# A change to a kernel

A Trainium2 kernel in raw Bass. Each change is traced through the code before it is run; then its result is given, and at the end why.

## The inputs

From the reference program:

~~~python
D_MODEL = 1024
BATCH = 1
SEQ = 512
DEPTH = 2
GRID_W = 64
CTX_LEN = 256
HEAD_DIM = 64
N_GROUPS = 4
GROUP_WIDTH = D_MODEL // N_GROUPS
MIX_WIDTH = N_GROUPS * GROUP_WIDTH
N_HEADS = GROUP_WIDTH // HEAD_DIM
N_KV_HEADS = N_HEADS // 2
KV_WIDTH = N_KV_HEADS * HEAD_DIM
WIN = 128
BLOCK = 128
NA_ROWS = 8
NA_COLS = 16
HGRN_CHUNK = 64
D_FF = 256 * ((8 * D_MODEL // 3 + 255) // 256)
CONV_W = 3
ROPE_BASE = 10000.0
ALPHA = (2 * DEPTH) ** 0.25
BETA = (8 * DEPTH) ** -0.25
EPS = 1e-6
IN_SPLIT = (GROUP_WIDTH, KV_WIDTH, KV_WIDTH,
            GROUP_WIDTH, KV_WIDTH, KV_WIDTH,
            GROUP_WIDTH, GROUP_WIDTH, GROUP_WIDTH, GROUP_WIDTH, GROUP_WIDTH,
            GROUP_WIDTH, GROUP_WIDTH, GROUP_WIDTH)
IN_WIDTH = sum(IN_SPLIT)
kernel_name = 'hybrid_parallel_groups_dit_block'
_drawn_inputs = setup_inputs
def setup_inputs(seed: int = 0) -> dict:
    key = jax.random.key(seed)
    ks = jax.random.split(key, 19)
    f32 = jnp.float32
    nrm = lambda k, shape, s: jax.random.normal(k, shape, f32) * s
    return {
        'x': nrm(ks[0], (BATCH, SEQ, D_MODEL), 1.0),
        'c': nrm(ks[1], (BATCH, D_MODEL), 1.0),
        'ctx': nrm(ks[2], (BATCH, CTX_LEN, D_MODEL), 1.0),
        'c_ctx': nrm(ks[3], (D_MODEL,), 1.0),
        'w_mod': nrm(ks[4], (DEPTH, D_MODEL, 6 * D_MODEL), 0.5 * D_MODEL ** -0.5),
        'b_mod': nrm(ks[5], (DEPTH, 6 * D_MODEL), 0.02),
        'w_in': nrm(ks[6], (DEPTH, D_MODEL, IN_WIDTH), D_MODEL ** -0.5),
        'w_out': nrm(ks[7], (DEPTH, MIX_WIDTH, D_MODEL), BETA * MIX_WIDTH ** -0.5),
        'ln_g': 1.0 + nrm(ks[8], (DEPTH, 2, D_MODEL), 0.02),
        'ln_b': nrm(ks[9], (DEPTH, 2, D_MODEL), 0.02),
        'attn_sink': nrm(ks[10], (DEPTH, N_HEADS), 1.0),
        'qk_norm': 1.0 + nrm(ks[11], (DEPTH, 2, HEAD_DIM), 0.02),
        'hgrn_lb_logits': nrm(ks[12], (2, DEPTH, GROUP_WIDTH), 1.0),
        'hgrn_onorm': 1.0 + nrm(ks[13], (DEPTH, GROUP_WIDTH), 0.02),
        'na_rpb': nrm(ks[14], (DEPTH, N_HEADS, 2 * NA_ROWS - 1, 2 * NA_COLS - 1), 0.1),
        'ffn_w_up': nrm(ks[15], (DEPTH, D_MODEL, 2 * D_FF), D_MODEL ** -0.5),
        'ffn_conv_w': nrm(ks[16], (DEPTH, CONV_W, 2 * D_FF), CONV_W ** -0.5),
        'ffn_conv_b': nrm(ks[17], (DEPTH, 2 * D_FF), 0.02),
        'ffn_w_down': nrm(ks[18], (DEPTH, D_FF, D_MODEL), BETA * D_FF ** -0.5),
    }
def setup_inputs(seed=0):
    import zlib
    import numpy as np
    out = dict(_drawn_inputs(seed))
    spreads = {}
    factors = {'ctx': 6.257,
     'c_ctx': 2.754,
     'b_mod': 5.721,
     'attn_sink': 64.0,
     'qk_norm': 8.0,
     'hgrn_lb_logits': 8.0,
     'hgrn_onorm': 47.695,
     'na_rpb': 64.0,
     'ffn_conv_b': 8.0}
    for name, (base, spread) in spreads.items():
        noise = np.random.default_rng([zlib.crc32(name.encode()), seed]).standard_normal(out[name].shape)
        drawn = base * np.exp(spread * noise) if base else spread * noise
        out[name] = jnp.asarray(drawn.astype(out[name].dtype))
    for name, factor in factors.items():
        out[name] = (out[name] * factor).astype(out[name].dtype)
    return out
~~~

## The kernel

This version passes the check below. Parts that the changes do not touch are left out, as marked.

~~~python
import concourse.bass as bass
from concourse import mybir
from contextlib import ExitStack
import math
D_MODEL, SEQ, CTX, DEPTH = 1024, 512, 256, 2
P = 128
KT = D_MODEL // P
TOK = SEQ + CTX
NLT, NCT = SEQ // P, CTX // P
NT = NLT + NCT
HEADS, HD = 4, 64
D_FF = 256 * ((8 * D_MODEL // 3 + 255) // 256)
FT = D_FF // P
ALPHA = (2 * DEPTH) ** 0.25
EPS = 1e-6
SCALE = HD ** -0.5
NEG = -1e30
LEVELS = 7
GRID_W, NA_ROWS, NA_COLS = 64, 8, 16
BIAS_ROWS = 2 * NA_ROWS - 2
SLOT = 2048
RING = 3
QE_DVE = 2
KDN = 4
DN_GROUPS = -(-FT // KDN)
QA, KVA, QB, KVB, QC, IC, FCF, FCB, GC, QD, KD, VD = range(12)
IN_ORDER = (QC, GC, IC, FCF, FCB, QA, KVA, QB, KVB, QD, KD, VD)
FEATURE = (QC, FCF, FCB, QD, KD)
LATENT_ONLY = (QA, QB, QC, GC, QD)
OWN_SLOTS = 9
MOD_FIRST = 8
def weight_stream():
    s = [("mod", 0, i, 0) for i in range(MOD_FIRST)]
    for l in range(DEPTH):
        extra = list(range(MOD_FIRST, 24)) if l == 0 else []
        for n, i in enumerate(IN_ORDER):
            s.append(("in", l, i, 0))
            for _ in range(2):
                if extra:
                    s.append(("mod", 0, extra.pop(0), 0))
        assert not extra
        s += [("out", l, n, g) for n in range(2) for g in range(KT // KDN)]
        nxt = list(range(24)) if l + 1 < DEPTH else []
        for j in range(FT):
            s.append(("up", l, j, 0))
            for _ in range(2 if j < 2 else 1):
                if nxt:
                    s.append(("mod", l + 1, nxt.pop(0), 0))
        assert not nxt
        s += [("down", l, n, g) for n in range(2) for g in range(DN_GROUPS)]
    return s
STREAM = weight_stream()
SLOT_AT = {key: n for n, key in enumerate(STREAM)}
def hybrid_backbone(nc, weights, x, ctx_in, consts, masks, params, bias_d, ln_rows, out):
    f32, u8 = mybir.dt.float32, mybir.dt.uint8
    ALU, ACT, AX = mybir.AluOpType, mybir.ActivationFunctionType, mybir.AxisListType.X
    stack = ExitStack()
    def sb(name, cols, dt=f32):
        return stack.enter_context(nc.sbuf_tensor(name, [P, cols], dt))
    def sem(name):
        return stack.enter_context(nc.semaphore(name))
    with stack:
        H = sb("H", NT * D_MODEL)
        X = sb("X", KT * TOK)
        U = sb("U", 21504)
        W = sb("W", 9984)
        WR = sb("WR", RING * SLOT)
        CN = sb("CN", 1024)
        MK = sb("MK", 2 * LEVELS * 64, u8)
        PR = sb("PR", 1312)
        MOD = sb("MOD", DEPTH * 96)
        SC = sb("SC", 104)
        ST = sb("ST", 4 * 32 + 64 + 64)
        PS = [stack.enter_context(nc.psum_tensor(f"PS{i}", [P, 1024], f32)) for i in range(4)]
        def bank(n, cols=512):
            return PS[n // 2][:, (n % 2) * 512:(n % 2) * 512 + cols]
        h3 = H[:, :].rearrange("p (t d) -> p t d", t=NT)
        x3 = X[:, :].rearrange("p (k t) -> p k t", k=KT)
        def uview(at, blocks, cols):
            return U[:, at:at + blocks * cols].rearrange("p (b c) -> p b c", b=blocks)
        cq, ci = uview(0, 2, TOK), uview(1536, NT, 256)
        cz = [uview(4608, 2, TOK), uview(3072, 2, TOK)]
        cg = uview(6144, NT, 256)
        qT = {"A": uview(7680, 2, TOK), "B": uview(11520, 2, TOK), "D": uview(15360, 2, TOK)}
        kT = {"A": uview(9216, 2, TOK), "B": uview(13056, 2, TOK), "D": uview(16896, 4, TOK)}
        vv = {"A": uview(10752, NT, 128), "B": uview(14592, NT, 128), "D": uview(19968, NT, 256)}
        biasv = U[:, 0:HEADS * BIAS_ROWS * 64].rearrange("p (h e) -> p h e", h=HEADS)
        g3 = uview(0, FT, TOK)
        ident = CN[:, 0:128]
        cosv = CN[:, 128:384].rearrange("p (t d) -> p t d", t=NLT)
        sinv = CN[:, 384:640].rearrange("p (t d) -> p t d", t=NLT)
        amask = CN[:, 640:1024]
        mk4 = MK[:, :].rearrange("p (d m t) -> p d m t", d=2, m=LEVELS)
        cvec = PR[:, 0:16]
        bmod = PR[:, 16:112].rearrange("p (l j) -> p l j", l=DEPTH)
        convp = PR[:, 112:464].rearrange("p (l w j) -> p l w j", l=DEPTH, w=4)
        lbl = PR[:, 464:472].rearrange("p (l e) -> p l e", l=DEPTH)
        qkn = PR[:, 472:728].rearrange("p (l w d) -> p l w d", l=DEPTH, w=2)
        onorm = PR[:, 728:1240].rearrange("p (l c) -> p l c", l=DEPTH)
        sinkv = PR[:, 1240:1248].rearrange("p (l h) -> p l h", l=DEPTH)
# ... lines 101 to 116 left out
        EX = [W[:, i * 1152:(i + 1) * 1152].rearrange("p (e t) -> p e t", e=9) for i in range(2)]
        QE = [W[:, 2304 + i * 1024:2304 + (i + 1) * 1024] for i in range(2)]
        QL = [q[:, P:].rearrange("p (m h t) -> p m h t", m=LEVELS, h=2) for q in QE]
        KE = [W[:, 4352 + i * 1024:4352 + (i + 1) * 1024].rearrange("p (e t) -> p e t", e=8) for i in range(2)]
        YB = [W[:, 6400 + i * 256:6400 + (i + 1) * 256] for i in range(2)]
        QK = [W[:, 6912 + i * 128:6912 + (i + 1) * 128] for i in range(2)]
        KB = [W[:, 7424 + i * 128:7424 + (i + 1) * 128] for i in range(4)]
        CB = [W[:, 7936 + i * 128:7936 + (i + 1) * 128] for i in range(2)]
        AT = [[W[:, 8192 + (2 * d + i) * 256:8192 + (2 * d + i + 1) * 256].rearrange("p (h t) -> p h t", h=2)
               for i in range(2)] for d in range(2)]
        SS = W[:, 9216:9728].rearrange("p (d b v) -> p d b v", d=2, b=2)
        KDT = [W[:, 9728 + i * 128:9728 + (i + 1) * 128] for i in range(2)]
        osq = W[:, 0:1536]
        PB = [W[:, i * 768:(i + 1) * 768] for i in range(3)]
        PT = [W[:, 2304 + i * 768:2304 + (i + 1) * 768] for i in range(2)]
        OB = [W[:, 3840 + i * 256:3840 + (i + 1) * 256] for i in range(2)]
# ... lines 133 to 138 left out
        DEC = ST[:, 216:220]
        at = [W[:, i * 768:(i + 1) * 768] for i in range(2)]
# ... lines 141 to 208 left out
        hid_ready = sem("hid_ready")
        zeroed = sem("zeroed")
        mac_done = sem("mac_done")
        padded = sem("padded")
        def has_ctx(l):
            return l + 1 < DEPTH
        def tiles(l):
            return NT if has_ctx(l) else NLT
# ... lines 217 to 319 left out
        LAG = 2
# ... lines 321 to 389 left out
        def ga_before(m):
            return sum(4 if has_ctx(l) else 2 for l, _ in res[:m])
        def ro_parts(n):
            return sum(4 if has_ctx(l) else 2 for l in range(n))
        def flat_end(l):
            return [o for o in flat if o.a.l <= l][-1].done
# ... lines 396 to 418 left out
        def wait_all(eng, *pairs):
            for s, v in pairs:
                if v > 0:
                    eng.wait_ge(s, v)
        def att_end(l):
            return len([a for a in atts if a.l <= l])
        def unit_end(l):
            us = [u for u in units if u.l <= l]
            return len(us), sum(u.out for u in us), sum(u.state for u in us)
        def mods_done(l):
            return 24 * (l + 1)
        def later_queries(eng, u, hh):
            rows = slice(64 * hh, 64 * hh + 64)
            for m in range(LEVELS):
                later = lambda a: a.rearrange("p (n f t) -> p n f t", f=2, t=P >> (m + 1))[:, :, 1 - u.d, :]
                ins = eng.tensor_tensor(QL[u.g % 2][rows, m, hh, :].rearrange("p (n t) -> p n t", t=P >> (m + 1)),
                                        later(EX[u.g % 2][rows, 1 + m, :]),
                                        later(cq[rows, u.b, u.t * P:(u.t + 1) * P]), ALU.mult)
            return ins
        block = stack.enter_context(nc.Block())
        @block.sync
        def _(sp):
            for dst, src in ((PR[:, 0:1248], params), (CN[:, :], consts), (W[:, 0:2 * LEVELS * 64], masks)):
                sp.dma_start(dst, src).then_inc(consts_in, 16)
            sp.dma_start(h3[:, 0:NLT, :], x.rearrange("(t p) d -> p t d", p=P)).then_inc(h_in, 16)
            sp.dma_start(h3[:, NLT:NT, :], ctx_in.rearrange("(t p) d -> p t d", p=P)).then_inc(h_in, 16)
            for n, key in enumerate(STREAM):
                if n >= RING:
                    sp.wait_ge(*release[STREAM[n - RING]])
                half = key[0] == "down" and key[3] == DN_GROUPS - 1 and FT % KDN
                cols = (FT % KDN) * 512 if half else SLOT
                sp.dma_start(ring[:, n % RING, 0:cols], weights[n, :, 0:cols]).then_inc(w_arrived[n % RING], 16)
        @block.tensor
        def _(pe):
            def slot(key):
                n = SLOT_AT[key]
                pe.wait_ge(w_arrived[n % RING], 16 * (n // RING + 1))
                return ring[:, n % RING, :]
            def mod_products(wk, b):
                for jj in range(2):
                    for k in range(KT):
                        mm = pe.matmul(bank(b)[:, 2 * jj:2 * jj + 2], wk[:, k, jj * P:(jj + 1) * P], scv[:, k, :],
                                       start=(k == 0), stop=(k == KT - 1))
                mm.then_inc(mod_sum, 1)
            def mod_sums(mac, out4):
                pe.wait_ge(mac_done, mac)
                for jj in range(2):
                    for v in range(2):
                        mm = pe.matmul(out4[:, 2 * jj + v:2 * jj + v + 1], macc[:, mac % 2, v, jj * P:(jj + 1) * P], ones,
                                       start=True, stop=True)
                mm.then_inc(mod_sum, 1)
# ... lines 470 to 540 left out
            def hgrn(l):
                us = units_of[l]
                wait_all(pe, (mod_done, own_of[l][-1].after[1]), (qk_in, max(j.r for j in jobs_of[l] if j.rope) + 1))
                def score_maps(u):
                    par = u.g % 2
                    pe.wait_ge(qe, u.no + 1)
                    pe.wait_ge(ke, u.g + 1)
                    if u.no >= 2:
                        pe.wait_ge(atd, u.no - 1)
                    pe.wait_ge(zeroed, l + 1)
                    for m in range(LEVELS):
                        mm = pe.matmul(PS[1 + u.no % 2][:, m * P:(m + 1) * P], KE[par][:, m, :],
                                       QL[par][:, m, :, :].rearrange("p h t -> p (h t)"), start=True, stop=True)
                    mm.then_inc(maps, 1)
                def turn_keys(u):
                    pe.wait_ge(ke, u.g + 1)
                    if u.ns >= 1:
                        pe.wait_ge(s_new, u.ns)
                    pe.transpose(bank(6)[:, 0:P], KE[u.g % 2][:, 7, :], ident).then_inc(kdt, 1)
                def outputs(u):
                    vslice = ci[:, u.t, u.b * P:(u.b + 1) * P]
                    if u.out:
                        ob = bank(7)
                        pe.wait_ge(atd, u.no + 1)
                        if u.no >= 1:
                            pe.wait_ge(o_out, u.no)
                        if u.step >= 1:
                            prev = [w for w in us if w.d == u.d and w.b == u.b and w.step == u.step - 1][0]
                            pe.wait_ge(s_new, prev.ns + 1)
                        pe.matmul(ob[:, P:P + 2], QK[u.g % 2], sel, start=True, stop=True)
                        for hh in range(2):
                            oh = ob[:, hh * 64:(hh + 1) * 64]
                            pe.matmul(oh, QE[u.g % 2][:, 0:P], SS[:, u.d, u.b, hh * 64:(hh + 1) * 64],
                                      start=True, stop=False)
                            mm = pe.matmul(oh, AT[u.d][u.no % 2][:, hh, :], vslice[:, hh * 64:(hh + 1) * 64],
                                           start=False, stop=True)
                        mm.then_inc(o_sum, 1)
                    if u.state:
                        pe.wait_ge(kd_in, u.ns + 1)
                        pe.matmul(bank(6)[:, 0:P], KDT[u.ns % 2], vslice, start=True, stop=True).then_inc(kv_sum, 1)
                for i in range(len(us) + 1):
                    if i < len(us) and us[i].out:
                        score_maps(us[i])
                    if i >= 1:
                        outputs(us[i - 1])
                    if i < len(us) and us[i].state:
                        turn_keys(us[i])
                    projections(l, beside[l, i])
                pe.wait_ge(ro_out, l + 1)
                pe.wait_ge(job_act, jobs_of[l][-1].after[0])
                n = 0
                for b in range(2):
                    for lo, hi in ((0, NLT), (NLT, tiles(l))):
                        if hi > lo:
                            for t in range(lo, hi):
                                mm = pe.transpose(bank(n)[:, (t - lo) * P:(t - lo + 1) * P],
                                                  cz[0][:, b, t * P:(t + 1) * P], ident)
                            mm.then_inc(ro_tp, 1)
                            n += 1
# ... lines 600 to 631 left out
                def values(a):
                    if a.h == 0 and a.quad - atts_of[l][0].quad >= 2:
                        pe.wait_ge(o_norm, a.quad - 1)
                    last = a.p_items[-1]
                    wait_all(pe, (pt_act, last.done[0]), (pt_dve, last.done[1]))
                    ob = bank(6 + a.quad % 2)[:, a.h * 64:(a.h + 1) * 64]
                    vc = slice(a.h * 64, a.h * 64 + 64) if a.grp == "D" else slice((a.h // 2) * 64, (a.h // 2) * 64 + 64)
                    for i, kt in enumerate(a.keys):
                        mm = pe.matmul(ob, PT[a.g % 2][:, i * P:(i + 1) * P], vv[a.grp][:, kt, vc],
                                       start=(i == 0), stop=(i == len(a.keys) - 1))
                    mm.then_inc(o_pv, 1)
# ... lines 643 to 672 left out
                def product(job, t, wk, k):
                    return pe.matmul(bank((job + 4) % 8), src[:, k, t * P:(t + 1) * P], wk[:, k % KDN, :],
                                     start=(k == 0), stop=(k == total - 1))
                def first_use(job):
                    if 4 <= job < 8:
                        pe.wait_ge(ga_in, ga_before(m + 1))
                    if job >= 8:
                        pe.wait_ge(acc_read, base + job - 8 + 1)
                def weights_of(n, g):
                    return slot(("out" if i == 0 else "down", l, n, g)).rearrange("p (k c) -> p k c", k=KDN)
# ... lines 683 to 717 left out
                    mm.then_inc(up_sum, 1)
            for l in range(DEPTH):
                transposes(2 * l)
                projections(l, own_of[l])
                hgrn(l)
                attention(l)
                spread_gates(2 * l)
                residual_products(2 * l)
                pe.wait_ge(acc_read, 2 * tiles_before[2 * l + 1])
                transposes(2 * l + 1)
                ffn_up(l)
                spread_gates(2 * l + 1)
                residual_products(2 * l + 1)
                pe.wait_ge(acc_read, 2 * tiles_before[2 * l + 2])
        @block.scalar
        def _(act):
            steps = [0]
            def step(ins):
                steps[0] += 1
                ins.then_inc(act_step, 1)
                act.wait_ge(act_step, steps[0])
            act.wait_ge(consts_in, 48)
            act.activation(SC[:, 0:16], cvec, ACT.Silu).then_inc(sc_ready, 1)
            act.wait_ge(dve_step, 2)
            act.activation(cexp[:, 8:16], cexp[:, 0:8], ACT.Exp).then_inc(e_lb, 1)
            def modulate_latent(m):
                l, j0, _ = stages[m]
                act.wait_ge(mod_done, MOD_FIRST if m == 0 else mods_done(l))
                for k in range(KT):
                    act.wait_ge(tp_lat, KT * m + k + 1)
                    act.activation(x3[:, k, 0:SEQ], bank(k % 2), ACT.Identity, bias=mod3[:, l, j0 + k, 0:1],
                                   scale=mod3[:, l, j0 + 8 + k, 0:1]).then_inc(x_lat, 1)
            def take_projections(l, js):
                dest = {QC: lambda a: cq[:, a, :], FCF: lambda a: cz[0][:, a, :], FCB: lambda a: cz[1][:, a, :],
                        QD: lambda a: qT["D"][:, a, :]}
                tok_dest = {IC: ci, GC: cg, VD: vv["D"]}
                for j in js:
                    if j.kind != "mod":
                        act.wait_ge(job_sum, j.sum)
                        ps3 = bank(j.bank).rearrange("p (i c) -> p i c", i=2)
                        if j.slot == KD:
                            lo, hi = (0, SEQ) if j.b == 0 else (SEQ, TOK)
                            act.wait_ge(padded, l + 1)
                            for hh in range(2):
                                rows = slice(64 * hh, 64 * hh + 64)
                                ins = act.activation(kT["D"][rows, 2 * j.a + hh, lo:hi], bank(j.bank)[rows, 0:hi - lo], ACT.Copy)
                        elif j.kind == "feat":
                            lo, hi = (0, SEQ) if j.b == 0 else (SEQ, TOK)
                            func, sc = {QC: (ACT.Silu, 1.0), FCF: (ACT.Exp, -1.0), FCB: (ACT.Exp, -1.0)}.get(
                                j.slot, (ACT.Copy, 1.0))
                            ins = act.activation(dest[j.slot](j.a)[:, lo:hi], bank(j.bank)[:, 0:hi - lo], func, scale=sc)
                        elif j.rope:
                            if j.slot in (KVA, KVB):
                                v = vv["A" if j.slot == KVA else "B"]
                                act.activation(v[:, 2 * j.a:2 * j.a + 2, :], ps3[:, :, P:], ACT.Copy)
                            if j.r >= 3:
                                act.wait_ge(roped, j.r - 2)
                            ins = act.activation(raw[:, j.r % 3, :], bank(j.bank), ACT.Copy)
                        else:
                            ins = act.activation(tok_dest[j.slot][:, 2 * j.a:2 * j.a + 2, :], ps3,
                                                 ACT.Silu if j.slot == GC else ACT.Copy)
                        ins.then_inc(job_act, 1)
                    for q in j.turns:
                        act.wait_ge(rot_tp, q.r + 1)
                        grp = "A" if q.slot in (QA, KVA) else "B"
                        tb = bank(6 + q.r % 2)
                        cols = slice(q.a * 256, q.a * 256 + 256)
                        if q.slot in (QA, QB):
                            ins = act.activation(qT[grp][:, :, cols], tb.rearrange("p (g t) -> p g t", g=2), ACT.Copy)
                        else:
                            act.wait_ge(padded, l + 1)
                            for hh in range(2):
                                rows = slice(64 * hh, 64 * hh + 64)
                                ins = act.activation(kT[grp][rows, hh, cols], tb[rows, 0:256], ACT.Copy)
                        ins.then_inc(qk_in, 1)
            def hgrn(l):
                us = units_of[l]
                for i in range(-3, len(us)):
                    if 0 <= i + 3 < len(us):
                        u = us[i + 3]
                        act.wait_ge(yk, u.g + 1)
                        act.activation(YB[u.g % 2], YB[u.g % 2], ACT.Ln).then_inc(lnr, 1)
                    if 0 <= i + 2 < len(us):
                        u = us[i + 2]
                        last = (P - 1, 0)[u.d]
                        act.wait_ge(subs, u.g + 1)
                        if u.g >= 2:
                            act.wait_ge(ke, u.g - 1)
                        if u.g >= 2 and units[u.g - 2].out:
                            act.wait_ge(qe, units[u.g - 2].no + 1)
                        if u.ns >= 4:
                            act.wait_ge(s_new, u.ns - 3)
                        E = EX[u.g % 2]
                        if u.out:
                            step(act.activation(E[:, 1:8, :], E[:, 1:8, :], ACT.Abs))
                        act.activation(E[:, 0, :], CB[u.g % 2], ACT.Exp)
                        act.activation(DEC[:, u.g % 4:u.g % 4 + 1], CB[u.g % 2][:, last:last + 1], ACT.Exp)
                        lo = 1 if u.out else 8
                        act.activation(E[:, lo:9, :], E[:, lo:9, :], ACT.Exp, scale=-1.0).then_inc(expd, 1)
                    if i >= 0 and us[i].state:
                        u = us[i]
                        act.wait_ge(kdt, u.ns + 1)
                        if u.ns >= 2:
                            act.wait_ge(kv_sum, u.ns - 1)
                        act.activation(KDT[u.ns % 2], bank(6)[:, 0:P], ACT.Copy).then_inc(kd_in, 1)
                    take_projections(l, beside.get((l, i), []))
                take_projections(l, beside[l, len(us)])
                n = 0
                for b in range(2):
                    for lo, hi in ((0, NLT), (NLT, tiles(l))):
                        if hi > lo:
                            act.wait_ge(ro_tp, ro_parts(l) + n + 1)
                            act.activation(x3[:, 4 + b, lo * P:hi * P], bank(n)[:, 0:(hi - lo) * P],
                                           ACT.Copy).then_inc(ro_in, 1)
                            n += 1
                act.dma_start(biasv, bias_d[l]).then_inc(bias_in, 16)
            def attention(l):
                au = atts_of[l]
                for i in range(len(au) + LAG + 3):
                    if i < len(au):
                        a = au[i]
                        sbk, pb = PS[a.g % 2], PB[a.g % 3]
                        nl = (a.hi - a.lo) * P
                        s4 = stat[:, a.quad % 4]
                        act.wait_ge(mx, a.g + 1)
                        if i >= 3:
                            act.wait_ge(p_tp, au[i - 3].p_items[-1].index + 1)
                        negm = s4[:, 3, a.h:a.h + 1]
                        if a.grp == "A":
                            act.activation(s4[:, 6, a.h:a.h + 1], sinkv[:, l, a.h:a.h + 1], ACT.Exp, bias=negm)
                        if nl and a.grp != "B":
                            act.activation(pb[:, 0:nl], pb[:, 0:nl], ACT.Exp, bias=negm,
                                           accum_out=s4[:, 4, a.h:a.h + 1])
                            act.activation(pb[:, nl:nl + CTX], sbk[:, 512:768], ACT.Exp, bias=negm, scale=SCALE,
                                           accum_out=s4[:, 5, a.h:a.h + 1]).then_inc(ex, 1)
                        else:
                            act.activation(pb[:, 0:nl + CTX], sbk[:, 512 - nl:768], ACT.Exp, bias=negm, scale=SCALE,
                                           accum_out=s4[:, 4, a.h:a.h + 1]).then_inc(ex, 1)
                    for o in items_at[l, i]:
                        if o.eng != "act":
                            continue
                        act.wait_ge(p_tp, o.index + 1)
                        tb = bank(4 + o.n % 2)
                        if o.kind == "p":
                            if o.a.g - au[0].g >= 2:
                                act.wait_ge(o_pv, o.a.g - 1)
                            act.activation(PT[o.a.g % 2][:, o.lo * P:o.hi * P], tb[:, 0:(o.hi - o.lo) * P],
                                           ACT.Copy).then_inc(pt_act, 1)
                        else:
                            k0 = {"A": 0, "B": 2, "D": 6}[o.a.grp]
                            act.activation(x3[:, k0:k0 + 2, o.a.t * P:(o.a.t + 1) * P],
                                           tb[:, 0:256].rearrange("p (k t) -> p k t", k=2),
                                           ACT.Copy).then_inc(pt_act, 1)
            def gates(m):
                l, i = res[m]
                base = ga_before(m)
                n = 0
                for v in range(2 if has_ctx(l) else 1):
                    for hf in range(2):
                        act.wait_ge(ga_sum, base + n + 1)
                        if n == 0:
                            act.dma_start(lnp, ln_rows[2 * l + i].partition_broadcast(P)).then_inc(ln_in, 16)
                        act.activation(gav[:, v, hf * 512:(hf + 1) * 512], bank(2 * v + hf), ACT.Copy).then_inc(ga_in, 1)
                        n += 1
            def ffn(l):
                n = TOK if has_ctx(l) else SEQ
                def gate(j):
                    jg = FT * l + j
                    act.wait_ge(conv_done, 2 * jg + 1)
                    if jg >= 2:
                        act.wait_ge(hid_ready, jg - 1)
                    act.activation(sl[jg % 2][:, 0:n], at[jg % 2][:, 0:n], ACT.Silu).then_inc(gate_ready, 1)
# ... lines 890 to 917 left out
        def _(dve):
            steps = [0]
            def mark(ins):
                steps[0] += 1
                ins.then_inc(dve_step, 1)
            def step(ins):
                mark(ins)
                dve.wait_ge(dve_step, steps[0])
# ... lines 926 to 964 left out
            def mod_out(l, i, src):
                b = bmod[:, l, 2 * i:2 * i + 2].unsqueeze(2).broadcast_to([P, 2, 2])
                o = mod3[:, l, 2 * i:2 * i + 2, :]
                s3 = src[:, 0:4].rearrange("p (j v) -> p j v", j=2)
                if 4 <= i < 8 or 16 <= i < 20:
                    step(dve.tensor_tensor(o, s3, b, ALU.add))
                    dve.tensor_scalar(o, o, 1.0, None, ALU.add).then_inc(mod_done, 1)
                else:
                    dve.tensor_tensor(o, s3, b, ALU.add).then_inc(mod_done, 1)
# ... lines 974 to 976 left out
            def modulate_context(m):
                l, j0, with_ctx = stages[m]
                if with_ctx:
                    for k in range(KT):
                        if k == 0:
                            dve.wait_ge(mod_done, MOD_FIRST if m == 0 else mods_done(l))
                        dve.wait_ge(tp_ctx, ctx_before[m] + k + 1)
                        dve.tensor_scalar(x3[:, k, SEQ:TOK], bank(2 + k % 2, 256), mod3[:, l, j0 + 8 + k, 1:2],
                                          mod3[:, l, j0 + k, 1:2], ALU.mult, ALU.add).then_inc(x_ctx, 1)
# ... lines 986 to 1033 left out
                for i in range(2):
                    t = 2 * j.a + i
                    s = rw[:, i * 256:i * 256 + heads * HD]
                    o = ro[:, i * 256:i * 256 + heads * HD]
                    a_ = ra[:, i * 256:i * 256 + heads * HD]
                    b_ = rb[:, i * 256:i * 256 + heads * HD]
                    mark(dve.tensor_tensor(a_.rearrange("p (h d) -> p h d", d=HD), s.rearrange("p (h d) -> p h d", d=HD),
                                           cosv[:, t, :].unsqueeze(1).broadcast_to([P, heads, HD]), ALU.mult))
                    s5 = s.rearrange("p (h a f d) -> p h a f d", a=2, f=2, d=HD // 4)
                    b5 = b_.rearrange("p (h a f d) -> p h a f d", a=2, f=2, d=HD // 4)
                    t5 = sinv[:, t, :].rearrange("p (a f d) -> p a f d", a=2, f=2)
                    for f in range(2):
                        ins = dve.tensor_tensor(b5[:, :, :, f, :], s5[:, :, :, 1 - f, :],
                                                t5[:, :, f, :].unsqueeze(1).broadcast_to([P, heads, 2, HD // 4]), ALU.mult)
                        mark(ins)
                dve.wait_ge(dve_step, steps[0])
                v4 = lambda w: w.rearrange("p (i c) -> p i c", i=2)[:, :, 0:heads * HD]
                dve.tensor_tensor(v4(ro), v4(ra), v4(rb), ALU.add).then_inc(roped, 1)
            def project(l):
                mods = [j for j in own_of[l] if j.kind == "mod"]
                for j in own_of[l]:
                    if j.kind != "mod" and j.first:
                        for q in mods[:2]:
                            mod_macs(q.key, q.mac)
                        mods = mods[2:]
                    if j.kind == "mod":
                        dve.wait_ge(mod_sum, MOD_FIRST + j.mac)
                        mod_out(0, j.slot, bank(5))
                    elif j.is_e:
                        lo, hi = (0, SEQ) if j.b == 0 else (SEQ, TOK)
                        d = 0 if j.slot == FCF else 1
                        z = cz[d][:, j.a, lo:hi]
                        e = 2 * d + j.a
                        dve.wait_ge(job_act, j.after[0])
                        step(dve.tensor_scalar(z, z, 1.0, None, ALU.add))
                        step(dve.reciprocal(z, z))
                        dve.tensor_scalar(z, z, oml4[:, l, e:e + 1], lb4[:, l, e:e + 1], ALU.mult,
                                          ALU.add).then_inc(e_in, 1)
                    elif j.rope:
                        rotate(j)
            def hgrn(l):
                us = units_of[l]
                dve.wait_ge(rot_tp, max(j.r for j in jobs_of[l] if j.rope) + 1)
                step(dve.memset(W[:, 2304:4352], 0.0))
                dve.memset(W[:, 8192:9728], 0.0).then_inc(zeroed, 1)
                dve.wait_ge(zeroed, l + 1)
                for i in range(-2, len(us) + 1):
                    if 0 <= i + 2 < len(us):
                        u = us[i + 2]
                        E, cb, ln = EX[u.g % 2], CB[u.g % 2], YB[u.g % 2]
                        dve.wait_ge(lnr, u.g + 1)
                        if u.g >= 2:
                            dve.wait_ge(expd, u.g - 1)
                            dve.wait_ge(ke, u.g - 1)
                            dve.wait_ge(subs, u.g)
                            if units[u.g - 2].out:
                                dve.wait_ge(qe, units[u.g - 2].no + 1)
                        r = slice(None, None, 1 - 2 * u.d)
                        step(dve.tensor_tensor_scan(cb[:, r], ln[:, 0:P][:, r], ln[:, P:2 * P][:, r], 0.0, ALU.add, ALU.add))
                        if u.out:
                            for m in range(LEVELS):
                                half = P >> (m + 1)
                                ref = half - 1 + u.d
                                c3 = cb.rearrange("p (n w) -> p n w", w=2 * half)
                                dve.tensor_tensor(E[:, 1 + m, :].rearrange("p (n w) -> p n w", w=2 * half), c3,
                                                  c3[:, :, ref:ref + 1].broadcast_to([P, P // (2 * half), 2 * half]),
                                                  ALU.subtract)
                        last = (P - 1, 0)[u.d]
                        dve.tensor_tensor(E[:, 8, :], cb, cb[:, last:last + 1].broadcast_to([P, P]),
                                          ALU.subtract).then_inc(subs, 1)
                    if 0 <= i + 1 < len(us) and us[i + 1].out:
                        u = us[i + 1]
                        dve.wait_ge(expd, u.g + 1)
                        if u.no >= 2:
                            dve.wait_ge(o_sum, u.no - 1)
                        dve.tensor_tensor(QE[u.g % 2][:, 0:P], EX[u.g % 2][:, 0, :], cq[:, u.b, u.t * P:(u.t + 1) * P],
                                          ALU.mult)
                        for hh in range(QE_DVE):
                            ins = later_queries(dve, u, hh)
                        ins.then_inc(qe, 1)
                    if 0 <= i < len(us) and us[i].out:
                        u = us[i]
                        if u.no >= 2:
                            dve.wait_ge(o_sum, u.no - 1)
                        dve.wait_ge(maps, u.no + 1)
                        maps4 = PS[1 + u.no % 2][:, 0:LEVELS * P].rearrange("p (m h c) -> p m h c", m=LEVELS, h=2)
                        for m in range(LEVELS):
                            w = P >> (m + 1)
                            dst = AT[u.d][u.no % 2].rearrange("p h (n f t) -> p h n f t", f=2, t=w)[:, :, :, 1 - u.d, :]
                            src = maps4[:, m, :, :].rearrange("p h (n t) -> p h n t", t=w)
                            msk = mk4[:, u.d, m, :].rearrange("p (n t) -> p n t", t=w).unsqueeze(1)
                            ins = dve.copy_predicated(dst, msk.broadcast_to([P, 2, 64 // w, w]), src)
                            if m < LEVELS - 1:
                                step(ins)
                        ins.then_inc(atd, 1)
                        dve.wait_ge(atd, u.no + 1)
                    if i >= 1:
                        u = us[i - 1]
                        if u.out:
                            dve.wait_ge(o_sum, u.no + 1)
                            o = cz[0][:, u.b, u.t * P:(u.t + 1) * P]
                            ob = bank(7)
                            if u.no:
                                dve.wait_ge(o_out, u.no)
                            base = ob[:, 0:P]
                            if u.d == 1:
                                step(dve.tensor_tensor(o, base, o, ALU.add))
                                base = o
                            for hh in range(2):
                                c = slice(64 * hh, 64 * hh + 64)
                                ins = dve.scalar_tensor_tensor(o[:, c], ci[:, u.t, u.b * P + 64 * hh:u.b * P + 64 * hh + 64],
                                                               ob[:, P + hh:P + hh + 1], base[:, c], ALU.mult, ALU.add)
                            ins.then_inc(o_out, 1)
                        if u.state:
                            dve.wait_ge(kv_sum, u.ns + 1)
                            if u.ns >= 1:
                                dve.wait_ge(s_new, u.ns)
                            for hh in range(2):
                                rows, cols = slice(64 * hh, 64 * hh + 64), slice(64 * hh, 64 * hh + 64)
                                s = SS[rows, u.d, u.b, cols]
                                ins = dve.scalar_tensor_tensor(s, s, DEC[rows, u.g % 4:u.g % 4 + 1], bank(6)[rows, cols],
                                                               ALU.mult, ALU.add)
                            ins.then_inc(s_new, 1)
                nt = tiles(l)
                dve.wait_ge(o_out, unit_end(l)[1])
                o3 = cz[0][:, :, 0:nt * P]
                n = 2 * nt * 2
                step(dve.tensor_tensor(osq[:, 0:n * HD].rearrange("p (b c) -> p b c", b=2), o3, o3, ALU.mult))
                dve.tensor_reduce(ross[:, 0:n], osq[:, 0:n * HD].rearrange("p (n d) -> p n d", d=HD), AX,
                                  ALU.add).then_inc(ro_sq, 1)
                dve.wait_ge(ro_rstd, l + 1)
                for b in range(2):
                    ob3 = cz[0][:, b, 0:nt * P].rearrange("p (n d) -> p n d", d=HD)
                    rr = ross[:, b * 2 * nt:(b + 1) * 2 * nt].unsqueeze(2).broadcast_to([P, 2 * nt, HD])
                    ins = dve.tensor_tensor(ob3, ob3, rr, ALU.mult)
                    mark(ins) if b == 0 else step(ins)
                for b in range(2):
                    obt = cz[0][:, b, 0:nt * P].rearrange("p (t c) -> p t c", c=P)
                    on = onorm[:, l, b * P:(b + 1) * P].unsqueeze(1).broadcast_to([P, nt, P])
                    ins = dve.tensor_tensor(obt, obt, on, ALU.mult)
                    mark(ins) if b == 0 else step(ins)
                for b in range(2):
                    obt = cz[0][:, b, 0:nt * P].rearrange("p (t c) -> p t c", c=P)
                    ins = dve.tensor_tensor(obt, obt, cg[:, 0:nt, b * P:(b + 1) * P], ALU.mult)
                ins.then_inc(ro_out, 1)
            def attention(l):
                au = atts_of[l]
                for i in range(len(au) + LAG + 3):
                    if i < len(au):
                        a = au[i]
                        sbk, pb = PS[a.g % 2], PB[a.g % 3]
                        nl = (a.hi - a.lo) * P
                        s4 = stat[:, a.quad % 4]
                        m1, m2, m3, negm = [s4[:, w, a.h:a.h + 1] for w in range(4)]
                        sink = sinkv[:, l, a.h:a.h + 1]
# ... lines 1189 to 1246 left out
                def normalise(t):
                    b = bnb[:, (tb + t) % 3, :]
                    dve.wait_ge(rstd_ready, tb + t + 1)
                    step(dve.scalar_tensor_tensor(h3[:, t, :], h3[:, t, :], b[:, 12:13], lnp[:, 0:1024], ALU.subtract,
                                                  ALU.mult))
                    dve.scalar_tensor_tensor(h3[:, t, :], h3[:, t, :], b[:, 14:15], lnp[:, 1024:2048], ALU.mult,
                                             ALU.add).then_inc(ln_done, 1)
# ... lines 1254 to 1282 left out
                            mod_macs(q.key, q.mac)
                        mods = mods[2 if u.j < 2 else 1:]
                    if u.kind == "mod":
                        dve.wait_ge(mod_sum, MOD_FIRST + u.mac)
                        mod_out(u.l + 1, u.j, PS[u.pos][:, 0:4])
                        continue
                    jg = FT * l + u.j
                    y = (at, vt)[u.half][jg % 2]
                    jj = u.half * FT + u.j
                    ps = PS[u.pos]
                    dve.wait_ge(base_ready, u.c + 1)
                    for lo, hi in segs:
                        ins = dve.scalar_tensor_tensor(y[:, lo + 1:hi], ps[:, lo:hi - 1], convp[:, l, 0, jj:jj + 1],
                                                       y[:, lo + 1:hi], ALU.mult, ALU.add)
                        mark(ins)
                    dve.wait_ge(dve_step, steps[0])
                    for lo, hi in segs:
                        ins = dve.scalar_tensor_tensor(y[:, lo:hi - 1], ps[:, lo + 1:hi], convp[:, l, 2, jj:jj + 1],
                                                       y[:, lo:hi - 1], ALU.mult, ALU.add)
                    ins.then_inc(conv_done, 1)
            rs = [0]
            for l in range(DEPTH):
                modulate_context(2 * l)
                project(l)
                hgrn(l)
                attention(l)
                residual(2 * l)
                modulate_context(2 * l + 1)
                ffn(l)
                residual(2 * l + 1)
        @block.gpsimd
        def _(pool):
            steps = [0]
            def step(ins):
                steps[0] += 1
                ins.then_inc(pool_step, 1)
                pool.wait_ge(pool_step, steps[0])
            roots = [0]
            pool.wait_ge(halves, 1)
            def head_roots(l):
                for j in jobs_of[l]:
                    if j.rope and j.slot in (QB, KVB):
                        heads = 4 if j.slot == QB else 2
                        pool.wait_ge(ss_ready, roots[0] + 1)
                        for i in range(2):
                            ins = pool.tensor_tensor(rss[:, 8 + 4 * i:8 + 4 * i + heads], rss[:, 4 * i:4 * i + heads],
                                                     mhalf[:, 0:heads], ALU.pow)
                        ins.then_inc(root_ready, 1)
                        roots[0] += 1
            def hgrn(l):
                us = units_of[l]
                pool.wait_ge(e_in, e_end[l])
                for i in range(-3, len(us)):
                    if 0 <= i + 3 < len(us):
                        u = us[i + 3]
                        f = cz[u.d][:, u.b, u.t * P:(u.t + 1) * P]
                        y = YB[u.g % 2]
                        if u.g >= 2:
                            pool.wait_ge(subs, u.g - 1)
                        if u.g >= 4:
                            pool.wait_ge(ke, u.g - 3)
                        pool.tensor_scalar(y[:, 0:P], f, 2.0 ** -60, None, ALU.max)
                        step(pool.tensor_scalar(y[:, P:2 * P], f, 2.0 ** -60, 2.0 ** 60, ALU.min, ALU.mult))
                        pool.tensor_scalar(y[:, P:2 * P], y[:, P:2 * P], 2.0 ** -63, None, ALU.max)
                        pool.tensor_scalar(KB[u.g % 4], f, -1.0, 1.0, ALU.mult, ALU.add).then_inc(yk, 1)
                    if 0 <= i + 1 < len(us):
                        u = us[i + 1]
                        pool.wait_ge(expd, u.g + 1)
                        pool.wait_ge(yk, u.g + 1)
                        if u.g >= 2:
                            w = units[u.g - 2]
                            if w.out:
                                pool.wait_ge(o_sum, w.no + 1)
                            if w.state:
                                pool.wait_ge(kdt, w.ns + 1)
                        lo = 0 if u.out else 7
                        if u.out:
                            pool.wait_ge(zeroed, l + 1)
                            pool.tensor_tensor(QK[u.g % 2], cq[:, u.b, u.t * P:(u.t + 1) * P], KB[u.g % 4], ALU.mult)
                            for hh in range(QE_DVE, 2):
                                later_queries(pool, u, hh)
                        pool.tensor_tensor(KE[u.g % 2][:, lo:8, :], EX[u.g % 2][:, 1 + lo:9, :],
                                           KB[u.g % 4].unsqueeze(1).broadcast_to([P, 8 - lo, P]), ALU.mult).then_inc(ke, 1)
                n = 2 * tiles(l) * 2
                pool.wait_ge(ro_sq, l + 1)
                step(pool.tensor_scalar(ross[:, 0:n], ross[:, 0:n], 1.0 / HD, EPS, ALU.mult, ALU.add))
                pool.tensor_tensor(ross[:, 0:n], ross[:, 0:n], mhalf[:, 0:n], ALU.pow).then_inc(ro_rstd, 1)
            def layer_norm(m):
                l, i = res[m]
                nt, tb = tiles(l), tiles_before[m]
                for t in range(nt):
                    b = bnb[:, (tb + t) % 3, :]
                    pool.wait_ge(bn_ready, tb + t + 1)
                    step(pool.tensor_scalar(b[:, 14:15], b[:, 13:14], EPS, None, ALU.add))
                    pool.tensor_tensor(b[:, 14:15], b[:, 14:15], mhalf[:, 0:1], ALU.pow).then_inc(rstd_ready, 1)
            def gated(l):
                n = TOK if has_ctx(l) else SEQ
                for j in range(FT):
                    jg = FT * l + j
                    pool.wait_ge(gate_ready, jg + 1)
                    pool.wait_ge(conv_done, 2 * jg + 2)
                    pool.tensor_tensor(g3[:, j, 0:n], sl[jg % 2][:, 0:n], vt[jg % 2][:, 0:n], ALU.mult).then_inc(hid_ready, 1)
            def pad_keys(l):
                if l:
                    pool.wait_ge(acc_sum, 2 * tiles_before[2 * l])
                    pool.wait_ge(rstd_ready, tiles_before[2 * l])
                for g in "ABD":
                    for hh in range(2):
                        ins = pool.memset(kT[g][64 * (1 - hh):64 * (1 - hh) + 64, hh::2, :], 0.0)
                ins.then_inc(padded, 1)
            for l in range(DEPTH):
                pad_keys(l)
                head_roots(l)
                hgrn(l)
                layer_norm(2 * l)
                gated(l)
                layer_norm(2 * l + 1)
def constants():
    import numpy as np
    f = np.float32
    t = np.arange(SEQ)
    pos = np.stack([t // GRID_W, t % GRID_W], -1).astype(f)
    nf = HD // 4
    inv = (f(10000.0) ** (-np.arange(nf, dtype=f) / f(nf))).astype(f)
    ang = (pos[:, :, None] * inv).astype(f)
    cos, sin = np.cos(ang), np.sin(ang)
    c = np.stack([cos, cos], 2).reshape(SEQ, HD)
    s = np.stack([-sin, sin], 2).reshape(SEQ, HD)
    rows = lambda a: a.reshape(NLT, P, HD).transpose(1, 0, 2).reshape(P, -1)
    i, j = np.arange(P)[:, None], np.arange(P)[None, :]
    am = np.concatenate([np.where(j >= i, 0, NEG), np.zeros((P, P)), np.where(j <= i, 0, NEG)], 1)
    cn = np.concatenate([np.eye(P), rows(c), rows(s), am], 1).astype(f)
    mk = np.zeros((P, 2, LEVELS, 64), f)
    for m in range(LEVELS):
        h = P >> (m + 1)
        same = (i // (2 * h)) == (j // (2 * h))
        late = (np.arange(P) % (2 * h)) >= h
        mk[:, 0, m, :] = (same & (i % (2 * h) < h))[:, late]
        mk[:, 1, m, :] = (same & (i % (2 * h) >= h))[:, ~late]
    return cn, mk.reshape(P, -1)
def kernel(x, c, ctx, c_ctx, w_mod, b_mod, w_in, w_out, ln_g, ln_b, attn_sink, qk_norm, hgrn_lb_logits,
           hgrn_onorm, na_rpb, ffn_w_up, ffn_conv_w, ffn_conv_b, ffn_w_down):
    import numpy as np
    import concourse.bacc as bacc
    from concourse.bass_utils import run_bass_kernel_spmd
    A = np.asarray
    f = np.float32
    w_mod, w_in, w_out, w_up, w_down = A(w_mod), A(w_in), A(w_out), A(ffn_w_up), A(ffn_w_down)
    weights = np.zeros((len(STREAM), P, SLOT), f)
    for n, (kind, l, i, g) in enumerate(STREAM):
        if kind == "up":
            w = w_up[l].reshape(KT, P, 2, FT, P)[:, :, :, i, :].transpose(1, 0, 2, 3)
        elif kind in ("mod", "in"):
            w = (w_mod if kind == "mod" else w_in)[l][:, i * 256:(i + 1) * 256].reshape(KT, P, 256).transpose(1, 0, 2)
            if kind == "in" and i in (QA, QB):
                w = w.reshape(P, KT, 2, 2, HD).transpose(0, 1, 3, 2, 4)
        else:
            w = (w_out if kind == "out" else w_down)[l][g * KDN * P:(g + 1) * KDN * P, i * 512:(i + 1) * 512]
# ... lines 1441 to 1464 left out
    aps = [nc.dram_tensor(f"in_{k}", v.shape, mybir.dt.from_np(v.dtype), kind="ExternalInput").ap()
           for k, v in arrays.items()]
    out = nc.dram_tensor("out_h", (SEQ, D_MODEL), mybir.dt.float32, kind="ExternalOutput").ap()
# ... lines 1468 to 1471 left out
~~~

## The check

Each version is built for the chip and then run in the instruction-level simulator with its race detector on. The run must end, and the outputs must be finite and agree with the reference within bounds. A version can fail by a data race, a semaphore race, a deadlock, NaN or inf, wrong values, a read of memory that it has not written, or a refusal by the build. The simulator fills memory that was never written with NaN and refuses most reads of bytes that still belong to an earlier tile. The race detector takes semaphore waits and drains, with what follows from them, as order. Queue order serves between TensorE's matmuls and transposes, except in the row-tile case below; on another engine it does not order a compute instruction's write after an earlier compute instruction's read, whatever the distance. It also counts as data races, when nothing orders them, two engines on one PSUM bank and 32-partition quadrant, reads included; two matmuls from different row tiles of one tiling mode into one bank and quadrant; and two Pool instructions in which different Q7 cores both read or both write the same 16 partitions, the cores being counted from each operand's start partition. A wait on an engine's compute instruction covers its earlier compute instructions. Most reads of SBUF or PSUM bytes last written under another tensor's name are refused, padding included.

## Change 1, to the kernel above

~~~diff
--- before.py
+++ after.py
@@ -20,7 +20,7 @@
 BIAS_ROWS = 2 * NA_ROWS - 2
 SLOT = 2048
 RING = 3
-QE_DVE = 2
+QE_DVE = 1
 KDN = 4
 DN_GROUPS = -(-FT // KDN)
 QA, KVA, QB, KVB, QC, IC, FCF, FCB, GC, QD, KD, VD = range(12)
@@ -792,6 +792,7 @@
                         ins.then_inc(qk_in, 1)
             def hgrn(l):
                 us = units_of[l]
+                act.preload_act_table_set("natural_log_exp_and_others")
                 for i in range(-3, len(us)):
                     if 0 <= i + 3 < len(us):
                         u = us[i + 3]
~~~

### Trace

1. The diff, hunk by hunk.
- Hunk 1: `QE_DVE` goes from 2 to 1. It bounds `range(QE_DVE)` on VectorE and `range(QE_DVE, 2)` on Pool, so `later_queries(.., hh=1)` moves to Pool. It touches `QL`, `EX`, `cq`, and the semaphores `qe`, `ke`, `expd`, `zeroed`, `o_sum`.
- Hunk 2: adds `act.preload_act_table_set("natural_log_exp_and_others")` at the head of ScalarE's `hgrn`. No buffer or semaphore is named.

2. What Pool now executes. `rows = slice(64, 128)`. For m = 0..6 it writes `QL[par][64:128, m, 1, :]`, which is W columns 2304 + par·1024 + 128 + m·128 + 64, 64 wide. It reads `EX[par][64:128, 1+m, :]` and `cq[64:128, u.b, ...]`. Shapes: m=0 gives [64,1,64], m=3 gives [64,8,8], m=6 gives [64,64,1]. All three operands are fp32 SBUF starting at partition 64, so no PSUM is involved and the operands are legal for Pool. None of the seven carries an increment.

3. Is the `QL` write visible to TensorE? `score_maps` waits `qe >= u.no+1` and `ke >= u.g+1`. The `KE` instruction with `.then_inc(ke, 1)` follows the seven on Pool, and a wait on an engine's compute instruction covers its earlier compute instructions. The `ke` wait closes this.

4. `QL` written after its earlier readers? For u.g >= 2 Pool waits `o_sum >= w.no+1`, w = `units[u.g-2]`, when `w.out`. That matmul follows `score_maps(w)` on TensorE, where matmuls complete in program order. When w has only state, Pool waits `kdt >= w.ns+1`, a transpose issued after the older score maps. After the memset of `W[:, 2304:4352]`, `pool.wait_ge(zeroed, l+1)` precedes the loop. VectorE writes rows 0:64 with hh=0 and `QE[:, 0:P]`, disjoint bytes.

5. `EX` and `cq` reads. `pool.wait_ge(expd, u.g+1)` orders the read after the Exp. The rewrite for unit g+2 is behind `dve.wait_ge(ke, u.g-1)` and `act.wait_ge(ke, u.g-1)`: for u.g=2 that is ke >= 1, Pool's unit 0 complete. `cq` is read by the `QK` line under the same waits just before. Each ordinary data dependency has its wait.

6. The Q7 core rule of the check: two Pool instructions race when different cores both read or both write the same 16 partitions, cores counted from each operand's start partition. The Pool sequence for the first unit with `u.out`, after the `zeroed` wait:
- (a) `pool.tensor_tensor(QK[..], cq[:, u.b, u.t*P:(u.t+1)*P], KB[..])`, start partition 0, 128 partitions.
- (b) seven `later_queries` instructions, start partition 64, 64 partitions.
- (c) `pool.tensor_tensor(KE[:, 0:8, :], EX[:, 1:9, :], KB...)`, start partition 0.
In (a), partitions 64-79 of `cq` are read by core 4, 80-95 by core 5, up to 112-127 by core 7. In (b), counted from partition 64, partitions 64-79 are read by core 0, up to 112-127 by core 3. The bytes overlap: each instruction of (b) reads half the columns of the same `cq[.., u.b, u.t*P:(u.t+1)*P]` block.

7. Does anything order (a) and (b)? No `wait_ge`, `step` or drain stands between them, and (a) has no increment. The Trainium skill, "GPSIMD Engine Reference", warns that consecutive Pool instructions are no barrier between cores: each core starts the next instruction once its own share is done. Cores 4 and 0 therefore read partitions 64-79 unordered, which is the case the check counts.

8. The same holds for (b) against (c). (b) reads `EX[64:128, 1..7]` with cores 0-3; (c) reads `EX[:, 1:9]` partitions 64-127 with cores 4-7, again with no wait between. On the write side, (a) and (c) write W partitions 64-127 from cores 4-7 and (b) from cores 0-3, at other columns. With `QE_DVE = 2` the loop was empty and every instruction here started at partition 0. The memsets of `pad_keys` also start at 64, but they write `kT` only, each half with a fixed core mapping per byte. The new pairs recur on every out unit, first and last, in both layers.

9. Semaphore counts. `qe` still gets one increment per out unit, now on the m=6 instruction of hh=0; `ins` is defined since the loop runs once. `ke` is unchanged and Pool gains no wait, so no new cycle forms.

10. Hunk 2. Its neighbours are `take_projections` before and `act.wait_ge(yk, ..)` then `Ln` after. The Trainium skill, "ScalarE: Activation LUTs", lists that set as holding exp and ln, with abs and copy in every set, and says the back end places loads where needed. The Trainium skill does not say how the builder treats this call; the verdict does not rest on it.

11. Weighing. Producer and consumer waits, counts and operand legality hold. The unordered reads of `cq` and `EX` partitions 64-127 by different Q7 cores are built into the instruction order and hold on every schedule, from the first out unit of layer 0. A build refusal of the preload would come earlier but nothing printed shows one. The forecast is a data race on Pool.

Verdict before the run: it fails with a data race (chance of passing: 12 in 100).

### Result

The version failed with a data race.

~~~text
RaceCondition: Serialization hazard (Pool instruction with Q7 core 4 reading SBUF partitions 64-79 then Pool instruction with Q7 core 0 reading SBUF partitions 64-79): the earlier instruction is Pool instruction #36 and engine Pool is only synchronized with Pool instructions through #33 when the current instruction issues; two Q7 cores both reading, or both writing, the same 16 SBUF partitions at the same time can corrupt data and hang the Pool engine (seen on trn2 hardware). Make the Pool engine wait for the earlier instruction's completion before it issues the current one.
Earlier instruction:
I-15745 :  PL TensorTensor wait:S[zeroed]>=1 out=[dt.float32@W_set+6912:[[9984, 128], [1, 128]]] in=[dt.float32@U_set+512:[[21504, 128], [1, 128]], dt.float32@W_set+7424:[[9984, 128], [1, 128]]] op=AluOpType.mult 
Current instruction:
I-15746 :  PL TensorTensor out=[dt.float32@W_set+641472:[[9984, 64], [1, 64]]] in=[dt.float32@W_set+639168:[[9984, 64], [1, 64]], dt.float32@U_set+1376832:[[21504, 64], [1, 64]]] op=AluOpType.mult 
~~~

## Trying a fix

Steps 6 and 7 found this: #36 is the `QK` product, whose core 4 reads partitions 64-79 of `cq` and `KB`; the current instruction is `later_queries` with `hh=1`, whose core 0 reads the same partitions. Giving Pool `hh=0` starts every operand at partition 0.

~~~diff
--- before.py
+++ after.py
@@ -1110,5 +1110,5 @@
                         dve.tensor_tensor(QE[u.g % 2][:, 0:P], EX[u.g % 2][:, 0, :], cq[:, u.b, u.t * P:(u.t + 1) * P],
                                           ALU.mult)
-                        for hh in range(QE_DVE):
+                        for hh in range(2 - QE_DVE, 2):
                             ins = later_queries(dve, u, hh)
                         ins.then_inc(qe, 1)
@@ -1361,5 +1361,5 @@
                             pool.wait_ge(zeroed, l + 1)
                             pool.tensor_tensor(QK[u.g % 2], cq[:, u.b, u.t * P:(u.t + 1) * P], KB[u.g % 4], ALU.mult)
-                            for hh in range(QE_DVE, 2):
+                            for hh in range(2 - QE_DVE):
                                 later_queries(pool, u, hh)
                         pool.tensor_tensor(KE[u.g % 2][:, lo:8, :], EX[u.g % 2][:, 1 + lo:9, :],
~~~

Pool's seven products now start at partition 0, so cores 0-3 serve partitions 0-63, as in the `QK` and `KE` instructions on both sides. VectorE takes rows 64-127, and the two engines' bytes stay disjoint. `qe`, `ke` and all waits keep their counts, and TensorE waits for both. The remaining risk is a second race on `QL` that the first fault hid; the printed waits speak against the race. Chance of passing: 88 in 100.

The patched version passed the check.

The run confirms that Pool passes with `hh=0` and VectorE with `hh=1`; the patched version was not run on a chip. It cures the fault without a wait: each engine keeps one half of the query products, and only which half changes. Nothing of the change is given up. Another place to mend is around Pool's seven products: completion waits before and after them would keep `hh=1` there, with added order.

## Why change 1 failed

The deciding rule comes from the check and the message: two Q7 cores, counted from each operand's start partition, may not both read, or both write, the same 16 partitions unordered. Before the change `range(2, 2)` was empty on Pool, and the neighbours of the `QK` line all started at partition 0, so each core met only its own partitions.

The message reports corruption and hangs seen on trn2. This kernel was not run on a chip.

The trace in hindsight. Steps 6 and 7 decided it.

Step 8 is false in "The memsets of `pad_keys` also start at 64": the three with `hh=0` do, the three with `hh=1` start at 0. Its "per byte" test is also not the rule, which goes by 16 partitions. Its pair of `later_queries` against `KE` was not reported, since the run stopped at the first pair; in the patched version both start at partition 0.

Step 10's "`take_projections` before" rested on left-out lines. The preload doubt is settled for the build: the failing version built, and the patched version keeps the call and passes.

To carry over. When a change adds or moves an instruction on Pool, map partitions to Q7 cores from each operand's start partition, for it and for the Pool instructions that no wait orders against it. Look for a completion wait wherever two cores read, or write, the same 16 partitions; where the work can be split either way and those other instructions start at 0, give Pool the slice that starts at 0.
